# A change to a kernel

A Trainium2 kernel in raw Bass. Each change is traced through the code before it is run; then its result is given, and at the end why.

## The inputs

From the reference program:

~~~python
D_MODEL = 1024
BATCH = 1
SEQ = 1024
DEPTH = 1
N_HEADS = 8
HEAD_DIM = 64
ATT_WIDTH = N_HEADS * HEAD_DIM
PATTERNS = ((128, 1), (512, 4), (2048, 16))
SSM_GROUPS = 16
SSM_GROUP_CH = 16
SSM_WIDTH = SSM_GROUPS * SSM_GROUP_CH
SSM_STATE = 64
D_FF = 2048
CONV_W = 3
IN_WIDTH = 3 * ATT_WIDTH + SSM_WIDTH + 2 * D_MODEL
EPS = 1e-6
NEG_INF = -1e30
CHUNK = 128
A_GROUPS = 8
A_WIDTH = 512
A_HEAD = A_WIDTH // A_GROUPS
B_WIDTH = 512
CONV_WIDTH = 3
C_WIDTH = 512
POOL_WINDOWS = (2, 4, 8, 16)
C_GROUP = C_WIDTH // len(POOL_WINDOWS)
IN_TOTAL = 3 * A_WIDTH + 4 * B_WIDTH + 2 * C_WIDTH + 3 * D_MODEL
RMS_EPS = 1e-6
LN_EPS = 1e-5
_first_inputs = second_inputs
_narrow_inputs = second_inputs
_drawn_inputs = setup_inputs
def setup_inputs(seed=0):
    out = dict(first_inputs(seed))
    for name, value in second_inputs(seed + 1).items():
        if name != "x":
            out[name + "_2"] = value
    return out
def setup_inputs(seed=0):
    import zlib
    import numpy as np
    out = dict(_drawn_inputs(seed))
    spreads = {}
    factors = {'g_mix': 8.0,
     'b_gate': 8.0,
     'a_re': 64.0,
     'a_im': 46.8,
     'log_dt': 55.544,
     'b_re': 64.0,
     'b_im': 57.88,
     'c_re': 64.0,
     'c_im': 58.752,
     'b_glu': 8.0,
     'g_ffn': 5.034,
     'b_conv': 7.328}
    for name, (base, spread) in spreads.items():
        noise = np.random.default_rng([zlib.crc32(name.encode()), seed]).standard_normal(out[name].shape)
        drawn = base * np.exp(spread * noise) if base else spread * noise
        out[name] = __import__('jax').numpy.asarray(drawn.astype(out[name].dtype))
    for name, factor in factors.items():
        out[name] = (out[name] * factor).astype(out[name].dtype)
    return out
~~~

## The kernel

This version passes the check below. Parts that the changes do not touch are left out, as marked.

~~~python
from contextlib import ExitStack, contextmanager
import numpy as np
import concourse.bass as bass
from concourse import mybir
ACT = mybir.ActivationFunctionType
ALU = mybir.AluOpType
F32 = mybir.dt.float32
F32R = mybir.dt.float32r
P = 128
T = 1024
D = 1024
KD = D // P
HALF = 512
NB = 256
HEADS, HD = 8, 64
# ... lines 16 to 21 left out
CHUNK = 8
NCH = T // CHUNK
LOGC = 3
FF = 2048
CONV = 3
W2 = 512
K2 = W2 // P
# ... lines 29 to 33 left out
MASKED = -1e30
N_US, N_QKV, N_GATE, N_PROJ, N_OUT, N_FFN = 0, 1, 7, 15, 19, 23
N_V2, N_S, N_P, N_WO, N_END = 55, 57, 85, 97, 101
# ... lines 37 to 42 stand in the diff
UNITS = ([(kind, 0, p) for p in range(1, 8) for kind in ("fa", "fv")]
         + [("gate", g, j) for g in range(2) for j in range(4)]
         + [("xc", 0, 0), ("zc", 0, 0), ("gate", 2, 0), ("xc", 0, 1), ("gate", 2, 1), ("zc", 0, 1), ("gate", 2, 2)]
# ... lines 46 to 49 left out
UNIT_OF = {u: n for n, u in enumerate(UNITS)}
# ... lines 51 to 59 left out
PREP_STEPS = 24
S5_DVE = dict(zeros_ready=1, krylov_ready=2, ct_ready=4, read_out_ready=5, bu_read=6, x_ready=8, y_read=9, y_gated=11, y_low=13)
S5_ACT = dict(dt_ready=1, turn_ready=3, drive_ready=4, taps_ready=6, yc_ready=7, y_active=9, sig_ready=11, y_high=13)
def unit_of(i):
    return N_F + i if i < NF else N_S + i - NF
def blocks_before(n):
    return min(max(n - N_F, 0), NF) + min(max(n - N_S, 0), NS - NF)
def units_before(n):
# ... lines 68 to 74 stand in the diff
    return sum(KIND[i] == "gate" for i in range(n % 2, n + 1, 2))
ROWS_A = dict(b_ada=48, g_mix=8, b_gate=16, g_ffn=8, b_conv=16, c=8, a_re=8, a_im=8, d_skip=2, b_glu=2,
# ... lines 77 to 79 left out
    at, out = 0, {}
# ... lines 81 to 84 left out
AHEAD = 3
# ... lines 86 to 122 left out
def build(nc, a, out):
    ctx = ExitStack()
    with ctx:
        base = -(-nc.sbuf_base // 512) * 512
        kib = 1024
        def at(name, shape, offset, dt=F32):
            return nc.alloc_sbuf_tensor_at(name, shape, dt, offset=base + offset)
        fence = ctx.enter_context(nc.sbuf_tensor("fence", [P, (nc.sbuf_top - base) // 4], F32))
        act_h = at("act_h", [P, KD, T], 0, F32R)
        act_l = at("act_l", [P, KD, T], 32 * kib, F32R)
        w_h = at("w_h", [P, 2, KD, NB], 64 * kib, F32R)
        w_l = at("w_l", [P, 2, KD, NB], 80 * kib, F32R)
        in2_h = at("in2_h", [P, 4, T], 96 * kib, F32R)
        in2_l = at("in2_l", [P, 4, T], 112 * kib, F32R)
        raw = at("raw", [P, 2, KD, NB], 128 * kib)
# ... lines 138 to 148 left out
        mod = keep("mod", [P, 48])
# ... lines 150 to 153 left out
        late = spot[0]
# ... lines 155 to 181 left out
        h_t = at("h_t", [P, KD, T], 160 * kib)
# ... lines 183 to 241 left out
        two, three = 159 * kib, 191 * kib
        assert spot[0] <= two, spot[0] / kib
        vg = at("vg", [P, QB, W2], three)
        merged = at("merged", [P, KD, T], two)
        w7_h = at("w7_h", [P, NPRE, KD // 2, P], 64 * kib, F32R)
        w7_l = at("w7_l", [P, NPRE, KD // 2, P], 80 * kib, F32R)
        sums_s = at("sum1", [P, KD // 2, P], 78 * kib), at("sum2", [P, KD // 2, P], 94 * kib)
        sums_f = at("sum1_f", [P, KD // 2, P], late), at("sum2_f", [P, KD // 2, P], late + 2 * kib)
        tsum = [at("tb12", [P, KD // 2, 4, HALF], 96 * kib, F32R), at("tb34", [P, KD // 2, 4, HALF], two, F32R)]
        tsum_f = [at("tb12_f", [P, KD // 2, 4, HALF], 96 * kib), at("tb34_f", [P, KD // 2, 4, HALF], two)]
        quads = at("quads", [P, 2, KD, T], 0)
# ... lines 253 to 258 stand in the diff
        o_sq = at("o_sq", [P, LAST_C * P], 96 * kib)
        o_ssq = at("o_ssq", [P, 5, QB], 104 * kib)
        tiles = [(h, qb) for h in range(HEADS) for qb in range(QB - 1, -1, -1)]
        NT = len(tiles)
        NH = QB
        STAGED = 5
# ... lines 265 to 278 left out
        ps = ctx.enter_context(nc.psum_tensor("ps", [P, 4, T], F32))
# ... lines 280 to 285 left out
        f_d = nc.dram_tensor("f_scratch", [2, 2 * KD, P, T], F32).ap()
# ... lines 287 to 306 left out
        def pair(name, n=2):
            return [ctx.enter_context(nc.semaphore(f"{name}{i}")) for i in range(n)]
        ada_in, w_in_, ws_in = pair("ada_in"), pair("w_in"), pair("ws_in")
# ... lines 310 to 312 left out
        x_in, dt_in = pair("x_in", QB // 2), ctx.enter_context(nc.semaphore("dt_in"))
        ada0_in, x2_out = pair("ada0_in", len(ADA_PARTS)), pair("x2_out")
        c_in = ctx.enter_context(nc.semaphore("c_in"))
        f_out, h2_out = (s["s5_in"], 16 * 7), (s["s5_store"], 16 * (3 + 2 * CHUNK))
        f_in = (s["u_in"], 16 * CHUNK), (s["s5_load"], 16 * (CHUNK + 2))
        h2_back = (s["y_in"], 16 + 64), (s["y_spill"], 64), (s["vec_in"], 32)
        hs_in, sg_in, op_in, g2_out, sig_in = x_in[0:3], x_in[3], ada0_in[4], ada0_in[0:2], ada0_in[2:4]
# ... lines 320 to 322 left out
        def later(count):
            return 32 + count
        def beyond(sem, count):
# ... lines 326 to 333 stand in the diff
        def col_a(name, j=0, n=1):
            return cols_a[:, at_a[name] + j:at_a[name] + j + n]
        def col_b(name, j=0, n=1):
            return cols_b[:, at_b[name] + j:at_b[name] + j + n]
        def weights(name, col, n=NB, row=0, k=KD):
            w = a[name][0]
            return w[row:row + k * P, :].rearrange("(k p) n -> p k n", p=P)[:, :, col]
        def raw_of(n):
            return raw[:, 0 if N_GATE + 1 < n < N_PROJ + 2 else n % 2]
        def slot(i):
            return ps[:, i, :]
# ... lines 345 to 348 left out
        def bank_of(n, name):
            i = 4 * (n % 2) + "abed".index(name)
# ... lines 351 to 356 stand in the diff
            return h_streams[b][:]
        def first_of(c):
            return tsum_f[0][:, c // 2, 2 * (c % 2), :]
        def second_of(c):
            return tsum_f[0][:, c // 2, 2 * (c % 2) + 1, :]
        def quarter_of(i):
            return i // 2, slice(HALF * (i % 2), HALF * (i % 2) + HALF)
# ... lines 364 to 399 left out
        def _(sp):
# ... lines 401 to 410 left out
            def first(k, col):
                sp.dma_start(raw[:, k, :, :], weights("w_in", bass.ds(col, NB))).then_inc(w_in_[k], 16)
            def first_chunks(lo, hi, done):
                sp.dma_start(raw[:, 0, lo:hi, :],
                             weights("w_in", bass.ds(3 * ATT, NB), row=lo * P, k=hi - lo)).then_inc(done, 16)
# ... lines 416 to 422 left out
            sp.dma_start(h_d[KD - 2:KD].rearrange("c p t -> p c t"), h_t[:, KD - 2:KD, :]).then_inc(h_top_out[0], 16)
            first(1, 0)
            for m, name in enumerate(("b_re", "b_im")):
                sp.dma_start(b_in[:, m], a[name][0].rearrange("(t g) n c -> (g n) t c", g=2)).then_inc(s["s5_in"], 16)
            for m, name in enumerate(("c_re", "c_im")):
# ... lines 428 to 430 left out
            sp.dma_start(w_glu[:], a["w_glu"][0].rearrange("(k p) n -> p k n", p=P)).then_inc(s["s5_in"], 16)
            sp.dma_start(h_d[0:KD - 2].rearrange("c p t -> p c t"), h_t[:, 0:KD - 2, :]).then_inc(s["h_out"], 16)
# ... lines 433 to 439 stand in the diff
                else:
                    sp.wait_ge(s["w_split"], splits_before(n - 1))
                sp.sem_inc(s["passed"], 1)
                sp.dma_start(raw_of(n)[:, 0:kc, :],
                             weights(name, bass.ds(col, NB), row=row, k=kc)).then_inc(w_in_[k], 16)
# ... lines 445 to 489 left out
            def head(h):
                e, row = h % 2, slice(HD * (h % 2), HD * (h % 2) + HD)
# ... lines 492 to 608 left out
            def load_down(j):
                n, q = N_D + j, j // 4
                load(n, n % 2, "w_down", j % 4 * NB, row=q * W2, kc=K2)
# ... lines 612 to 616 left out
            def f_back(q, hl, dst, tok=slice(0, T)):
                sp.dma_start(dst.bitcast(F32), f_d[hl, 4 * q:4 * q + 4, :, tok].rearrange("c p t -> p c t"))\
                  .then_inc(f_in[q % 2][0], 16)
            for j in range(4):
                load_up(j)
            for n in range(NF):
# ... lines 623 to 626 left out
                if n == NF - 1:
                    sp.wait_ge(*beyond(f_out, 32 * (KD - 1)))
                    for th in range(2):
                        sp.wait_ge(s["prod_done"], NPRE * n + 1 + th)
# ... lines 631 to 633 left out
                elif KIND[n] == "fa":
                    f_store(UNITS[n][2] - 1)
            sp.wait_ge(s["prod_done"], NPRE * (NF - 1) + 5)
            sp.wait_ge(*beyond(h2_out, 32))
            def h_back2(i, c):
                sp.dma_start(h_t[:, c, :], h2_d[c].rearrange("c p t -> p c t")).then_inc(h2_back[i][0], 16)
            for i in range(2):
                h_back2(i, slice(2 * i, 2 * i + 2))
            load_down(2)
# ... lines 643 to 650 stand in the diff
                load_down(j)
# ... lines 652 to 664 stand in the diff
            for h in range(2):
                for c in range(K2):
# ... lines 667 to 788 left out
        def _(pool):
# ... lines 790 to 818 left out
                pool_step = Steps(pool, s["staged"])
# ... lines 820 to 853 left out
            stage_step = Steps(pool, s["staged"])
# ... lines 855 to 891 left out
            def unit_weights(i):
                n = unit_of(i)
                w = raw[:, n % 2]
                w11, w12, w21, w22 = (w[:, k:KD:2, P * h:P * h + P] for h in range(2) for k in range(2))
                sum1, sum2 = sums_f if i < NF else sums_s
                pool.wait_ge(w_in_[n % 2], 16 * (n // 2 + 1))
                if i:
                    pool.wait_ge(s["w7_done"], NPRE * i)
                    pool.wait_ge(s["sum_done"], 4 * i)
                if i == NF:
                    pool.wait_ge(s["gemm"], units_before(N_V2) + 3)
                nc.gpsimd.tensor_tensor(sum1[:], w21, w22, ALU.add).then_inc(s["sum_done"], 1)
                pool.wait_ge(s["sum_done"], 4 * i + 1)
                nc.gpsimd.tensor_tensor(sum2[:], sum1[:], w11, ALU.subtract).then_inc(s["sum_done"], 1)
                nc.gpsimd.tensor_tensor(w21, w11, w21, ALU.subtract).then_inc(s["sum_done"], 1)
                pool.wait_ge(s["sum_done"], 4 * i + 3)
                for o, x in enumerate((sum2[:], w11, sum1[:], w22, w21, w12, w12)):
                    if o == 6:
                        pool.wait_ge(s["w7_done"], NPRE * i + 6)
                        nc.gpsimd.tensor_tensor(w12, w12, sum2[:], ALU.subtract).then_inc(s["sum_done"], 1)
                        pool.wait_ge(s["sum_done"], 4 * i + 4)
                    pool.wait_ge(s["w7_high"], NPRE * i + o + 1)
                    nc.gpsimd.tensor_tensor(w7_l[:, SLOTS[o]], x, w7_h[:, SLOTS[o]].bitcast(F32), ALU.subtract)\
                      .then_inc(s["w7_done"], 1)
            def single_behind(n, m, i, kc):
                pool.wait_ge(s["prod_done"], NPRE * (i - 1) + (5 if m else 2))
# ... lines 918 to 926 stand in the diff
                late_half_first(n)
            for i in range(NF, NS):
# ... lines 929 to 952 left out
        def _(pe):
# ... lines 954 to 970 left out
            def product_pair(slots, k, kc, high, low, ready, base=0, split=None, head=None, within={}):
                for c in range(kc):
# ... lines 973 to 985 left out
                    for i in range(4):
# ... lines 987 to 992 left out
                        for p, (w, x) in enumerate(((w_h, high), (w_h, low), (w_l, high))):
                            last = nc.tensor.matmul(slot(slots[cg])[:, tok], w[:, k, c, P * cg:P * cg + P], x[:, c, tok],
                                                    start=(c == 0 and p == 0), stop=(c == kc - 1 and p == 2),
                                                    skip_group_check=True)
                        if c == kc - 1 and i % 2:
                            last.then_inc(s["gemm"], 1)
            def rows_chunk(dst, k, t0, t, c):
                tok = slice((t0 + t) * P, (t0 + t + 1) * P)
                for p, (w, x) in enumerate(((w_h, act_h), (w_h, act_l), (w_l, act_h))):
                    last = nc.tensor.matmul(dst[:, NB * t:NB * t + NB], x[:, c, tok], w[:, k, c, :],
                                            start=(c == 0 and p == 0), stop=(c == KD - 1 and p == 2),
                                            skip_group_check=True)
# ... lines 1005 to 1010 left out
            def split_done(n):
                pe.wait_ge(s["w_split"], splits_before(n) + 1)
# ... lines 1013 to 1224 left out
            def values(u):
# ... lines 1226 to 1240 left out
                for j in range(2):
                    first, second = 4 * u + 2 * j, 4 * u + 2 * j + 1
# ... lines 1243 to 1294 left out
            for cg in range(2):
                product(slot(2 + cg), 0, cg, KD, act_h, act_l).then_inc(s["gemm"], 1)
            for th in range(2):
                for u in range(4):
                    if th == 0:
                        split_done(N_OUT + 2 + u // 2)
# ... lines 1301 to 1306 left out
                    product_half(slot(u), 1 - u // 2, u % 2, KD, act_h, act_l, th, after=after)\
                        .then_inc(s["gemm"] if th else s["first_half"], 1)
            def seventh(n, o, bank, high, low, first, ready=None):
# ... lines 1310 to 1316 stand in the diff
                                                skip_group_check=True)
                last.then_inc(s["prod_done"], 1)
            def quarter_tokens(x, odd, th):
                return lambda c: x[:, 2 * c + odd, HALF * th:HALF * th + HALF]
            def sums(i, hl):
                return lambda c: tsum[i // 2][:, c, 2 * (i % 2) + hl, :]
# ... lines 1323 to 1328 left out
            def unit(n, early=0):
                fresh = n in (0, NF)
# ... lines 1331 to 1390 left out
            product_half(slot(0), 1, 0, KD, act_h, act_l, 1, each=s["u_ready"], base=U_FFN + KD).then_inc(s["gemm"], 1)
            product_half(slot(1), 1, 1, KD, act_h, act_l, 1).then_inc(s["gemm"], 1)
            product_half(slot(2), 0, 0, KD, act_h, act_l, 1).then_inc(s["gemm"], 1)
            product(slot(3), 0, 1, KD, act_h, act_l).then_inc(s["gemm"], 1)
            for n in range(NF):
                unit(n)
            def down_half(dst, q, cg, k, th, rest=None, after={}):
                tok = slice(HALF * th, HALF * th + HALF)
                for c in range(K2):
                    if rest is not None and c == K2 // 2:
                        split_done(rest)
                    high, low = down_operand(q, c, tok)
                    for p, (w, x) in enumerate(((w_h, high), (w_h, low), (w_l, high))):
                        last = nc.tensor.matmul(dst[:, tok], w[:, k, c, P * cg:P * cg + P], x,
                                                start=(c == 0 and p == 0), stop=(c == K2 - 1 and p == 2))
# ... lines 1406 to 1418 stand in the diff
                    else:
                        pe.wait_ge(s["down_read"], AHEAD + 8 * q + u - 3)
# ... lines 1421 to 1426 stand in the diff
                for u in range(4, KD):
                    n = N_D + 12 + u // 2
                    after = {}
                    if th == 0:
                        if u == 4:
                            pe.wait_ge(s["down_read"], AHEAD + 8 * 3 + 1)
# ... lines 1433 to 1442 left out
            def rows_of(h, b, t):
                bank = V2_BANKS[h][t]
                return ps[:, bank // 2, HALF * (bank % 2) + NB * b:HALF * (bank % 2) + NB * b + NB]
            def rows_tile(h, b, t, c):
                tok = slice((4 * h + t) * P, (4 * h + t + 1) * P)
                for p, (w, x) in enumerate(((w_h, act_h), (w_h, act_l), (w_l, act_h))):
                    last = nc.tensor.matmul(rows_of(h, b, t), x[:, c, tok], w[:, 1 - b, c, :],
                                            start=(c == 0 and p == 0), stop=(c == KD - 1 and p == 2),
                                            skip_group_check=True)
# ... lines 1452 to 1494 left out
            def branch_product(m, cg):
                dst = slot(2 * (m % 2) + cg)
                for th in range(2):
                    for c in range(K2):
                        high, low = operand(m // 4, c, th)
# ... lines 1500 to 1565 left out
        def _(act):
# ... lines 1567 to 1771 left out
            def weights_high(i, o):
                n = unit_of(i)
                w = raw[:, n % 2]
                w11, w12, w21, w22 = (w[:, k:KD:2, P * h:P * h + P] for h in range(2) for k in range(2))
                sum1, sum2 = sums_f if i < NF else sums_s
                src, need = ((sum2[:], 2), (w11, 0), (sum1[:], 2), (w22, 0), (w21, 3), (w12, 0), (w12, 4))[o]
                act.wait_ge(w_in_[n % 2], 16 * (n // 2 + 1))
                if need:
                    act.wait_ge(s["sum_done"], 4 * i + need)
                if i == 0:
                    act.wait_ge(s["gemm"], units_before(N_FFN) + (2 if o < 3 else 4))
                elif i == NF:
                    act.wait_ge(s["gemm"], units_before(N_V2) + (3 if o < 3 else 4))
                else:
                    act.wait_ge(s["prod_done"], NPRE * (i - 1) + o + 1)
                A.activation(w7_h[:, SLOTS[o]], src, ACT.Copy).then_inc(s["w7_high"], 1)
            def part(n, i, func, sem, dst=None):
                if i == 0:
                    act.wait_ge(s["prod_done"], NPRE * n + 6)
                    act.wait_ge(s["r_done"], n + 1)
                    A.activation(dst if dst is not None else quad(n, 0), bank_of(n, "a"), func).then_inc(s["c11_act"], 1)
                    act.wait_ge(s["c11_act"], n + 1 - units_of(TIMES_FIRST, n))
                    return
                act.wait_ge(s["c_done"], 3 * n + {3: 1, 2: 2, 1: 3}[i])
# ... lines 1796 to 1802 stand in the diff
                if o == 0:
                    act.wait_ge(s["prod_done"], NPRE * n + 2)
                    if n not in (0, 1, NF, NF + 1):
                        act.wait_ge(*released(n - 2))
                    A.activation(quad(n, 0), bank_of(n, "a"), ACT.Copy).then_inc(s["p_copied"], 1)
                else:
                    act.wait_ge(s["prod_done"], NPRE * n + 3)
                    A.activation(quad(n, 3), bank_of(n, "e"), ACT.Copy).then_inc(s["p_copied"], 1)
            def conv_first(p, cg):
                c = 2 * p + cg
                if p:
                    act.wait_ge(*beyond(f_out, 32 * p))
# ... lines 1815 to 1840 left out
            for n in range(NF):
# ... lines 1842 to 1879 left out
                if kind == "fa":
                    act.wait_ge(*row_free(n))
                    part(n, 0, ACT.Copy, None, r3[:, 0, 0:HALF])
# ... lines 1883 to 1887 left out
                    f_high(p, 1)
                if more:
# ... lines 1890 to 1895 stand in the diff
                A.activation(slot(c % 4)[:, tok] if c else acc[:], h_t[:, c, tok], ACT.Square).then_inc(s["sq_ready"], 1)
            def h_out2(half):
                act.wait_ge(s["down_read"], AHEAD + 24 + (12 if half else 4))
                act.dma_start(x2_d[4 * half:4 * half + 4].rearrange("c p t -> p c t"), h_t[:, 4 * half:4 * half + 4, :])\
                   .then_inc(x2_out[half], 16)
            def root2(th, src):
                act.wait_ge(s["sums_ready"], 3 + th)
                A.activation(stat[:, 0, 4 * th:4 * th + 4], src, ACT.Sqrt, scale=1.0 / D, bias=eps_sq[:])\
# ... lines 1904 to 1913 left out
            norm_high(U_IN2, slice(0, HALF), lambda c: norm_buf[c % 2], None,
                      {1: lambda: square2(5, 1), 3: lambda: square2(6, 1), 5: lambda: square2(7, 1)},
                      place=first_of)
# ... lines 1917 to 1945 left out
            for n in range(NF, NS):
# ... lines 1947 to 1969 left out
                def place(i):
# ... lines 1971 to 2004 left out
        def _(dve):
# ... lines 2006 to 2218 left out
                v.tensor_copy(prob_t_of(t)[:, 0:HALF], slot(2)[:, 0:HALF]).then_inc(s["ptc0"], 1)
# ... lines 2220 to 2329 left out
            def add_square(c, th=None):
# ... lines 2331 to 2334 left out
                src = sq[:, c % 2, tok] if c < 4 else slot(c % 4)[:, tok]
# ... lines 2336 to 2360 left out
            sum_step = Steps(dve, s["t_sum"])
            def token_sums(phase, b):
                first, x11, x12, x21, x22 = tsum_f[1], *(tsum_f[0][:, b, i, :] for i in range(4))
                t3, t4 = first[:, b, 1, :], first[:, b, 3, :]
                if phase:
                    dve.wait_ge(x2_out[b // 2], 16)
                else:
                    dve.wait_ge(*beyond(h2_out, 32))
                sum_step(v.tensor_tensor(t3, x22, x12, ALU.subtract))
                sum_step(v.tensor_tensor(x12, x12, x11, ALU.subtract))
# ... lines 2371 to 2377 stand in the diff
                if n not in (0, 1, NF, NF + 1):
                    dve.wait_ge(*released(n - 2))
                dve.wait_ge(s["prod_done"], NPRE * n + 2)
                dve.wait_ge(s["p_copied"], 2 * n + 1)
                v.tensor_tensor(quad(n, 1), bank_of(n, "b"), quad(n, 0), ALU.add).then_inc(s["q_done"], 1)
            def out_of(n, i):
                if KIND[n] in ROWS_FIRST:
                    cg, tok = quarter_of(i)
                    return r3[:, cg, tok]
                return quad(n, i)
            def middle(n):
                dve.wait_ge(s["prod_done"], NPRE * n + 5)
# ... lines 2390 to 2397 left out
            def last_sum(n):
                dve.wait_ge(s["prod_done"], NPRE * n + 7)
# ... lines 2400 to 2415 left out
            def conv_rest(p, cg):
                dve.wait_ge(s["acc_ready"], 2 * p + 2 - cg)
                a, row = r3[:, cg, :], r3[:, 2 + cg, :]
                for j in range(1, CONV):
                    ins = v.scalar_tensor_tensor(row[:, j:T], a[:, 0:T - j], col_b("w_conv", j * (FF // P) + 2 * p + cg), row[:, j:T],
# ... lines 2421 to 2466 left out
                if kind == "fv":
                    multiplied(n, 2, 1, last=True)
# ... lines 2469 to 2475 stand in the diff
                        dve.wait_ge(*beyond(h2_back[u // 2], 16))
                    if u == 0:
                        dve.wait_ge(s["down_read"], AHEAD + 8 * q)
                    v.scalar_tensor_tensor(h_t[:, u, :], slot(u % 4), mod[:, 5 * KD + u:5 * KD + u + 1], h_t[:, u, :],
                                           ALU.mult, ALU.add).then_inc(s["down_read"], 1)
                    if last and u == 1:
                        dve.wait_ge(s["sq_ready"], 13)
# ... lines 2483 to 2488 stand in the diff
                 .then_inc(s["sq_used"], 1)
            def add_squares(c):
# ... lines 2491 to 2498 left out
            def residual2(u, th):
# ... lines 2500 to 2502 left out
                else:
                    dve.wait_ge(s["gemm"], base_d + 8 * 3 + u + 1)
                v.scalar_tensor_tensor(h_t[:, u, tok], slot(u % 4)[:, tok], mod[:, 5 * KD + u:5 * KD + u + 1], h_t[:, u, tok],
                                       ALU.mult, ALU.add).then_inc(s["down_read"], 1)
            def root_on_diagonal(count, row, cols, d):
# ... lines 2508 to 2515 stand in the diff
            step(v.tensor_scalar(final_sq[:], final_sq[:], RMS_EPS, None, ALU.add))
            quarter(3, True)
# ... lines 2518 to 2533 left out
            dve.wait_ge(s["gemm"], units_before(N_V2))
# ... lines 2535 to 2545 left out
            def normalised_rows(tiles):
# ... lines 2547 to 2550 left out
                for t in tiles:
# ... lines 2552 to 2554 left out
                    ins = v.tensor_tensor(vg[:, t, :], vg[:, t, :], ln_b[:], ALU.add)
# ... lines 2556 to 2566 left out
            def window_sums(c, levels):
# ... lines 2568 to 2575 left out
                for j in levels:
                    h = 2**j
                    src, dst = r3[:, 3 - j % 2 if j else c % 2, :], r3[:, 2 + j % 2, :]
                    step(v.tensor_copy(dst[:, 0:h], src[:, 0:h]))
                    step(v.tensor_tensor(dst[:, h:T], src[:, h:T], src[:, 0:T - h], ALU.add))
            def windows(c):
                x, src = r3[:, c % 2, :], r3[:, 2 + c % 2, :]
# ... lines 2583 to 2600 left out
            def gated_rows(n, row):
                kinds = ("z", "zb", "zc")
                dve.wait_ge(s["c11_act"], n + 1 - units_of(TIMES_FIRST, n))
                for i, (q, count) in enumerate(((0, 0), (3, 1), (2, 2), (1, 3))):
                    if count:
                        dve.wait_ge(s["z_act"], 3 * (units_of(kinds, n) - 1) + count)
                    ins = times(n, row, q)
# ... lines 2608 to 2769 left out
~~~

## The check

Each version is built for the chip and then run in the instruction-level simulator with its race detector on. The run must end, and the outputs must be finite and agree with the reference within bounds. A version can fail by a data race, a semaphore race, a deadlock, NaN or inf, wrong values, a read of memory that it has not written, or a refusal by the build. The simulator fills memory that was never written with NaN and refuses most reads of bytes that still belong to an earlier tile.

## Change 1, to the kernel above

~~~diff
--- before.py
+++ after.py
@@ -37,6 +37,7 @@
 N_F = N_FFN + 2
 NF = 14
 N_D = N_F + NF
+N_DB, DB = N_D + 4, 4
 NS, NPRE = NF + N_P - N_S, 7
 SLOTS = (4, 5, 6, 0, 1, 2, 3)
 T_ORDER = (2, 0, 1, 3)
@@ -68,7 +69,7 @@
     n -= blocks_before(n)
     return 2 * n if n <= N_PROJ else 30 + 4 * (n - N_PROJ) if n <= N_OUT else 2 * n + 8
 def splits_before(n):
-    return n - blocks_before(n)
+    return n - blocks_before(n) - min(max(n - N_DB, 0), DB)
 def units_of(kinds, n):
     return sum(k in kinds for k in KIND[:n + 1])
 def same_side(n):
@@ -253,6 +254,7 @@
         h_streams = [at(f"h_stream{b}", [P, 2, HALF], (68 + 8 * b) * kib) for b in range(4)]
         diag_f = at("diag_f", [P, QB // 2, P], 192 * kib)
         r3 = at("r3", [P, 4, T], three)
+        block_quads = at("block_quads", [P, 2, 4, HALF], three)
         y_t = at("y_t", [P, KD, T], 160 * kib)
         o_row = at("o_row", [P, 2, D], 192 * kib)
         g_row = at("g_row", [P, D], 200 * kib)
@@ -326,8 +328,11 @@
             return sem[0], sem[1] + count
         rden_out, rden_in, rden_ready, o_norm = (s["const_in"], 16), (s["h_out"], 16), (s["colt_read"], 1), (s["c_ready"], 6)
         h_top_out, y_back = (s["y_in"], 0), (s["y_in"], 16)
+        block_low, block_high, block_sum = (s["staged"], PREP_STEPS + STAGED * HEADS), (s["p_ready"], NT), (s["pt1"], NT // 2)
+        block_prod, block_copy, block_step = (s["s_ready"], NT), (s["ptshort"], NT // 2), (s["ptc0"], NT // 2)
+        f_first = (s["y_spill"], 64 + 16)
         w_first, wst_masked = (s["wst_masked"], 0), (s["wst_masked"], 2)
-        op_ready = (op_in, later(64)), beyond(f_in[0], 64 + 32 + 32), (op_in, later(64 + 32))
+        op_ready = (op_in, later(64)), beyond(f_in[0], 64 + 64 + 32 + 32), (op_in, later(64 + 32))
         at_a, n_a = places(ROWS_A)
         at_b, n_b = places(ROWS_B)
         assert n_a == P
@@ -351,6 +356,26 @@
             return ps[:, i // 2, HALF * (i % 2):HALF * (i % 2) + HALF]
         def extra_of(n):
             return slot(2 * (n % 2) + 1)
+        def block_weights(n):
+            w = raw[:, n % 2]
+            w11, w12, w21, w22 = (w[:, k:K2:2, P * h:P * h + P] for h in range(2) for k in range(2))
+            return w11, w12, w21, w22, *(w[:, K2 + i, :].rearrange("p (b n) -> p b n", b=2) for i in range(4))
+        def block_sources(n):
+            w11, w12, w21, w22, sum1, less1, sum2, less2 = block_weights(n)
+            return sum2, w11, sum1, w22, less1, w12, less2
+        def block_place(w, n, o):
+            return w[:, n % 2, o, :].rearrange("p (b n) -> p b n", b=2)
+        def block_bank(j, name):
+            i = 4 * (j % 2) + "abed".index(name)
+            return ps[:, i // 2, HALF * (i % 2):HALF * (i % 2) + HALF]
+        def block_quad(j, i):
+            return block_quads[:, j % 2, i, :]
+        def block_part(b, k):
+            return 4 * b + 2 * k + 1
+        def block_tokens(hl, i, b):
+            if i < 2:
+                return tsum[0][:, 2 * b + i, hl, :]
+            return (act_h, act_l)[hl][:, 4 * b + 1 if i == 2 else 4 + 2 * b, HALF:T]
         def quad(n, i):
             return quads[:, n % 2, 2 * i, HALF:T]
         def h_stream(b):
@@ -433,7 +458,9 @@
             for sem in [s[n] for n in RAISED] + gate_out:
                 sp.sem_inc(sem, AHEAD)
             def load(n, k, name, col, row=0, kc=KD):
-                if N_F <= n - 2 < N_D or N_S <= n - 2 < N_P:
+                if N_DB <= n - 2 < N_DB + DB:
+                    sp.wait_ge(*beyond(block_low, NPRE * (n - 2 - N_DB + 1)))
+                elif N_F <= n - 2 < N_D or N_S <= n - 2 < N_P:
                     sp.wait_ge(s["w7_done"], NPRE * blocks_before(n - 1))
                 elif N_GATE + 1 < n < N_PROJ + 2:
                     sp.wait_ge(s["w_split"], splits_before(n))
@@ -643,8 +670,10 @@
             f_store(KD - 1)
             load_down(3)
             sp.wait_ge(s["prod_done"], NPRE * NF)
-            for hl in range(2):
-                f_back(1, hl, (act_h, act_l)[hl][:, 1:KD:2, :])
+            for b, done in enumerate((f_first[0], f_in[1][0])):
+                for hl in range(2):
+                    sp.dma_start((act_h, act_l)[hl][:, 4 * b + 1:4 * b + 4:2, :].bitcast(F32),
+                                 f_d[hl, 4 + 2 * b:6 + 2 * b].rearrange("c p t -> p c t")).then_inc(done, 16)
             sp.wait_ge(*beyond(f_out, 32 * KD))
             h_back2(2, slice(4, KD))
             for j in range(4, 7):
@@ -652,13 +681,19 @@
             base_d = units_before(N_D)
             sp.wait_ge(s["gemm"], base_d + KD)
             sp.wait_ge(s["x_used"], NF // 2)
-            for hl in range(2):
-                f_back(2, hl, (act_h, act_l)[hl][:, 0:KD:2, :])
-            load_down(7)
-            sp.wait_ge(s["gemm"], base_d + KD + 1)
+            def f_third(c, tok):
+                for hl in range(2):
+                    sp.dma_start((act_h, act_l)[hl][:, 2 * c:2 * c + 3:2, tok].bitcast(F32),
+                                 f_d[hl, 8 + c:10 + c, :, tok].rearrange("c p t -> p c t")).then_inc(f_in[0][0], 16)
+            f_third(0, slice(0, T))
+            f_third(2, slice(0, HALF))
+            for j in range(7, 10):
+                load_down(j)
+            sp.wait_ge(s["gemm"], base_d + 2 * KD)
+            f_third(2, slice(HALF, T))
             for hl in range(2):
                 f_back(3, hl, (in2_h, in2_l)[hl][:])
-            for j in range(8, 16):
+            for j in range(10, 16):
                 load_down(j)
             sp.dma_start(ln_g[:], a["ln_g_2"].partition_broadcast(P).rearrange("p a n -> p (a n)")).then_inc(s["late_in"], 16)
             sp.dma_start(ln_b[:], a["ln_b_2"].partition_broadcast(P).rearrange("p a n -> p (a n)")).then_inc(s["late_in"], 16)
@@ -918,9 +953,17 @@
                 split(n, n % 2, 16 * (n // 2 + 1), None, kc)
             for i in range(NF):
                 unit_weights(i)
+            def block_lows(j):
+                n = N_DB + j
+                for o, x in enumerate(block_sources(n)):
+                    pool.wait_ge(*beyond(block_high, NPRE * j + o + 1))
+                    nc.gpsimd.tensor_tensor(block_place(w_l, n, o), x, block_place(w_h, n, o).bitcast(F32), ALU.subtract)\
+                      .then_inc(block_low[0], 1)
             for j in range(16):
                 if j < 2:
                     single_behind(N_D + j, j, NF, K2)
+                elif N_DB <= N_D + j < N_DB + DB:
+                    block_lows(N_D + j - N_DB)
                 else:
                     single(N_D + j, K2)
             for n in (N_V2, N_V2 + 1):
@@ -1310,7 +1353,7 @@
                 pe.wait_ge(s["w7_done"], NPRE * n + o + 1)
                 for c in range(KD // 2):
                     if ready is not None:
-                        pe.wait_ge(s["t_low"], (16 if n >= NF else 0) + 4 * c + ready)
+                        pe.wait_ge(s["t_low"], (24 if n >= NF else 0) + 4 * c + ready)
                     for p, (w, x) in enumerate(((w7_h, high), (w7_h, low), (w7_l, high))):
                         last = nc.tensor.matmul(bank_of(n, bank), w[:, SLOTS[o], c, :], x(c),
                                                 start=(first and c == 0 and p == 0), stop=(c == KD // 2 - 1 and p == 2),
@@ -1406,13 +1449,52 @@
                     if c in after:
                         after[c]()
                 return last
-            for q in range(4):
-                for u in range(4 if q == 3 else KD):
+            def block_product(j, o, bank, high, low, first, ready=None):
+                n = N_DB + j
+                pe.wait_ge(*beyond(block_low, NPRE * j + o + 1))
+                for b in range(2):
+                    if ready is not None:
+                        pe.wait_ge(s["t_low"], 16 + 4 * b + ready)
+                    for p, (w, x) in enumerate(((w_h, high), (w_h, low), (w_l, high))):
+                        last = nc.tensor.matmul(block_bank(j, bank), w[:, n % 2, o, P * b:P * b + P], x(b),
+                                                start=(first and b == 0 and p == 0), stop=(b == 1 and p == 2),
+                                                skip_group_check=True)
+                if o < NPRE - 1:
+                    last.then_inc(block_prod[0], 1)
+                else:
+                    last.then_inc(s["gemm"], 2)
+            def block_plain(x, k, th):
+                return lambda b: x[:, block_part(b, k), HALF * th:HALF * th + HALF]
+            def block_sums(i, hl):
+                return lambda b: block_tokens(hl, i, b)
+            def block_unit(j):
+                def bank_free(drained, step):
+                    if j < 2:
+                        pe.wait_ge(s["down_read"], AHEAD + 2 * j + drained)
+                    else:
+                        pe.wait_ge(*beyond(block_step, 9 * (j - 2) + step))
+                fresh = j == 0
+                bank_free(5, 2)
+                block_product(j, 0, "b", block_sums(1, 0), block_sums(1, 1), True, 3 if fresh else None)
+                bank_free(5, 7)
+                block_product(j, 1, "a", block_plain(act_h, 0, 0), block_plain(act_l, 0, 0), True)
+                bank_free(6, 8)
+                block_product(j, 2, "e", block_sums(0, 0), block_sums(0, 1), True, 2 if fresh else None)
+                bank_free(6, 4)
+                block_product(j, 3, "d", block_sums(3, 0), block_sums(3, 1), True, 4 if fresh else None)
+                pe.wait_ge(*beyond(block_step, 9 * j + 1))
+                block_product(j, 4, "b", block_sums(2, 0), block_sums(2, 1), False, 1 if fresh else None)
+                pe.wait_ge(*beyond(block_copy, 2 * j + 1))
+                block_product(j, 5, "a", block_plain(act_h, 1, 0), block_plain(act_l, 1, 0), False)
+                pe.wait_ge(*beyond(block_copy, 2 * j + 2))
+                block_product(j, 6, "e", block_plain(act_h, 1, 1), block_plain(act_l, 1, 1), False)
+            def plain_quarter(q, units):
+                for u in units:
                     n = N_D + 4 * q + u // 2
                     if u % 2 == 0:
                         split_done(n)
                     if u == 0:
-                        pe.wait_ge(*beyond(f_in[q % 2], 32 + 32 * (q // 2) + (0 if q % 2 else 32)))
+                        pe.wait_ge(*beyond(f_in[q % 2], 64))
                     if q == 0 and u < 4:
                         pe.wait_ge(s["c_done"], 3 * (NF - 1 + u // 2))
                         c11_out(NF - 2 + u // 2)
@@ -1421,6 +1503,22 @@
                     for th in range(2):
                         last = down_half(slot(u % 4), q, u % 2, n % 2, th)
                     last.then_inc(s["gemm"], 1)
+            plain_quarter(0, range(KD))
+            for j in range(DB):
+                block_unit(j)
+            for th in range(2):
+                pe.wait_ge(*beyond(f_in[0], 64 + 64 + 32 * th))
+                for u in range(4):
+                    n = N_D + 8 + u // 2
+                    if th == 0:
+                        if u % 2 == 0:
+                            split_done(n)
+                        pe.wait_ge(*beyond(block_step, 9 * (2 + u // 2) + 7 + u % 2))
+                    last = down_half(slot(u), 2, u % 2, n % 2, th)
+                    if th:
+                        last.then_inc(s["gemm"], 1)
+            plain_quarter(2, range(4, KD))
+            plain_quarter(3, range(4))
             def spread(count, dst, d):
                 everywhere(count, dst, d).then_inc(s["rstd_ready"], 1)
             for th in range(2):
@@ -1796,7 +1894,7 @@
                 A.activation(dst if dst is not None else quad(n, i), quad(n, i), func).then_inc(sem, 1)
             def sums_high(phase, b):
                 for j, i in enumerate(T_ORDER):
-                    act.wait_ge(s["t_sum"], 16 * phase + 4 * b + (1, 2, 4, 4)[j])
+                    act.wait_ge(s["t_sum"], 28 * phase + 4 * b + (1, 2, 4, 4)[j])
                     A.activation(tsum[i // 2][:, b, 2 * (i % 2), :], tsum_f[i // 2][:, b, 2 * (i % 2) + 1, :], ACT.Copy)\
                      .then_inc(s["t_high"], 1)
             def copies(n, o):
@@ -1890,6 +1988,36 @@
                     weights_high(n + 1, 6)
             for cg in range(2):
                 f_high(KD - 1, cg)
+            def block_sums_high(b):
+                for j, i in enumerate(T_ORDER):
+                    act.wait_ge(s["t_sum"], 16 + 6 * b + (3, 4, 6, 6)[j])
+                    A.activation(block_tokens(0, i, b), block_tokens(1, i, b).bitcast(F32), ACT.Copy).then_inc(s["t_high"], 1)
+            def block_weights_high(j):
+                n = N_DB + j
+                act.wait_ge(w_in_[n % 2], 16 * (n // 2 + 1))
+                for o, x in enumerate(block_sources(n)):
+                    if (3, 0, 1, 0, 2, 0, 4)[o]:
+                        act.wait_ge(*beyond(block_sum, 4 * j + (3, 0, 1, 0, 2, 0, 4)[o]))
+                    if j < 2 or o == NPRE - 1:
+                        act.wait_ge(s["gemm"], units_before(n - 1))
+                    else:
+                        act.wait_ge(*beyond(block_prod, (NPRE - 1) * (j - 2) + o + 1))
+                    A.activation(block_place(w_h, n, o), x, ACT.Copy).then_inc(block_high[0], 1)
+            def block_copies(j):
+                if j < 2:
+                    act.wait_ge(*beyond(f_out, 32 * KD))
+                for i, (bank, place, step) in enumerate((("a", 0, 2), ("e", 3, 5))):
+                    act.wait_ge(*beyond(block_prod, (NPRE - 1) * j + 2 + i))
+                    if j >= 2:
+                        act.wait_ge(*beyond(block_step, 9 * (j - 2) + step))
+                    A.activation(block_quad(j, place), block_bank(j, bank), ACT.Copy).then_inc(block_copy[0], 1)
+            for b in range(2):
+                block_sums_high(b)
+            block_weights_high(0)
+            for j in range(DB):
+                block_copies(j)
+                if j + 1 < DB:
+                    block_weights_high(j + 1)
             def square2(c, th=None):
                 tok = slice(0, T) if th is None else slice(HALF * th, HALF * th + HALF)
                 act.wait_ge(s["down_read"], AHEAD + 24 + c + 1 + (4 if th else 0))
@@ -2371,7 +2499,7 @@
                 sum_step(v.tensor_tensor(x22, x22, x12, ALU.subtract))
                 sum_step(v.tensor_tensor(t4, x22, x21, ALU.subtract))
                 for j, i in enumerate(T_ORDER):
-                    dve.wait_ge(s["t_high"], 16 * phase + 4 * b + j + 1)
+                    dve.wait_ge(s["t_high"], 24 * phase + 4 * b + j + 1)
                     v.tensor_tensor(tsum[i // 2][:, b, 2 * (i % 2) + 1, :], tsum_f[i // 2][:, b, 2 * (i % 2) + 1, :],
                                     tsum[i // 2][:, b, 2 * (i % 2), :].bitcast(F32), ALU.subtract).then_inc(s["t_low"], 1)
             def from_first(n):
@@ -2469,7 +2597,72 @@
             for cg in range(2):
                 f_low(KD - 1, cg)
             base_d = units_before(N_D)
-            def quarter(q, last):
+            def block_token_sums(b):
+                dve.wait_ge(*beyond(f_in[1] if b else f_first, 32))
+                x11, x12, x21, x22 = (tsum_f[0][:, 2 * b + k, th, :] for k in range(2) for th in range(2))
+                t3, t4 = quads[:, 1, 4 * b + 1, HALF:T], quads[:, 1, 4 + 2 * b, HALF:T]
+                for k in range(2):
+                    row = block_part(b, k)
+                    ins = v.tensor_tensor(tsum_f[0][:, 2 * b + k, 0:2, :].rearrange("p h t -> p (h t)"),
+                                          act_h[:, row, :].bitcast(F32), act_l[:, row, :].bitcast(F32), ALU.add)
+                    if k:
+                        sum_step(ins)
+                    else:
+                        ins.then_inc(s["t_sum"], 1)
+                        sum_step.n += 1
+                sum_step(v.tensor_tensor(t3, x22, x12, ALU.subtract))
+                sum_step(v.tensor_tensor(x12, x12, x11, ALU.subtract))
+                sum_step(v.tensor_tensor(x22, x22, x12, ALU.subtract))
+                sum_step(v.tensor_tensor(t4, x22, x21, ALU.subtract))
+            def block_tokens_low(b):
+                for j, i in enumerate(T_ORDER):
+                    dve.wait_ge(s["t_high"], 16 + 4 * b + j + 1)
+                    low = block_tokens(1, i, b)
+                    v.tensor_tensor(low, low.bitcast(F32), block_tokens(0, i, b).bitcast(F32), ALU.subtract).then_inc(s["t_low"], 1)
+            def block_weight_sums(j):
+                n = N_DB + j
+                w11, w12, w21, w22, sum1, less1, sum2, less2 = block_weights(n)
+                dve.wait_ge(w_in_[n % 2], 16 * (n // 2 + 1))
+                v.tensor_tensor(sum1, w21, w22, ALU.add).then_inc(block_sum[0], 1)
+                v.tensor_tensor(less1, w11, w21, ALU.subtract).then_inc(block_sum[0], 1)
+                dve.wait_ge(*beyond(block_sum, 4 * j + 1))
+                v.tensor_tensor(sum2, sum1, w11, ALU.subtract).then_inc(block_sum[0], 1)
+                dve.wait_ge(*beyond(block_sum, 4 * j + 3))
+                v.tensor_tensor(less2, w12, sum2, ALU.subtract).then_inc(block_sum[0], 1)
+            def block_out(j):
+                def done(ins):
+                    ins.then_inc(block_step[0], 1)
+                def onto(i, src):
+                    cg, tok = quarter_of(i)
+                    c = 2 * j + cg
+                    done(v.scalar_tensor_tensor(h_t[:, c, tok], src, mod[:, 5 * KD + c:5 * KD + c + 1], h_t[:, c, tok],
+                                                ALU.mult, ALU.add))
+                dve.wait_ge(*beyond(block_prod, (NPRE - 1) * j + 2))
+                dve.wait_ge(*beyond(block_copy, 2 * j + 1))
+                done(v.tensor_tensor(block_quad(j, 1), block_bank(j, "b"), block_quad(j, 0), ALU.add))
+                dve.wait_ge(*beyond(block_prod, (NPRE - 1) * j + 5))
+                done(v.tensor_tensor(block_quad(j, 2), block_bank(j, "b"), block_quad(j, 0), ALU.add))
+                dve.wait_ge(*beyond(block_copy, 2 * j + 2))
+                dve.wait_ge(*beyond(block_step, 9 * j + 2))
+                done(v.tensor_tensor(block_quad(j, 3), block_quad(j, 2), block_quad(j, 3), ALU.add))
+                done(v.tensor_tensor(block_quad(j, 2), block_quad(j, 2), block_bank(j, "d"), ALU.subtract))
+                dve.wait_ge(*beyond(block_step, 9 * j + 3))
+                onto(3, block_quad(j, 3))
+                dve.wait_ge(*beyond(block_step, 9 * j + 4))
+                onto(2, block_quad(j, 2))
+                dve.wait_ge(*beyond(block_prod, (NPRE - 1) * j + 6))
+                onto(0, block_bank(j, "a"))
+                dve.wait_ge(s["gemm"], base_d + KD + 2 * j + 2)
+                done(v.tensor_tensor(block_quad(j, 1), block_bank(j, "e"), block_quad(j, 1), ALU.add))
+                dve.wait_ge(*beyond(block_step, 9 * j + 8))
+                onto(1, block_quad(j, 1))
+                if j + 2 < DB:
+                    block_weight_sums(j + 2)
+                dve.wait_ge(*beyond(block_step, 9 * j + 9))
+                dve.sem_inc(s["down_read"], 2)
+            behind_first = {0: lambda: block_token_sums(0), 1: lambda: block_tokens_low(0), 2: lambda: block_token_sums(1),
+                            3: lambda: block_tokens_low(1), 4: lambda: block_weight_sums(0), 5: lambda: block_weight_sums(1)}
+            def quarter(q, last, behind={}):
                 for u in range(4 if last else KD):
                     dve.wait_ge(s["gemm"], base_d + 8 * q + u + 1)
                     if q == 0 and u in (0, 2, 4):
@@ -2483,6 +2676,8 @@
                         v.tensor_scalar(acc[:], acc[:], final_sq[:, 0:1], None, ALU.mult).then_inc(s["sq_used"], 1)
                     if last and u >= 1:
                         add_squares(u)
+                    if u in behind:
+                        behind[u]()
             def add_scaled(c, th, src):
                 tok = slice(0, T) if th is None else slice(HALF * th, HALF * th + HALF)
                 v.scalar_tensor_tensor(acc[:, tok], src, final_sq[:, c:c + 1], acc[:, tok], ALU.mult, ALU.add)\
@@ -2508,8 +2703,11 @@
                 dve.wait_ge(s["std_ready"], count)
                 step(v.reciprocal(stat[:, row, cols], stat[:, row - 1, cols]))
                 on_diagonal(d, stat[:, row, cols])
-            for q in range(3):
-                quarter(q, False)
+            quarter(0, False, behind_first)
+            dve.wait_ge(s["down_read"], AHEAD + KD)
+            for j in range(DB):
+                block_out(j)
+            quarter(2, False)
             dve.wait_ge(*beyond(f_out, 32 * KD))
             step(v.tensor_tensor(gain2[:], col_b("g_final", 0, KD), col_b("norm_g_2", 0, KD), ALU.mult))
             step(v.tensor_tensor(final_sq[:], col_b("g_final", 0, KD), col_b("g_final", 0, KD), ALU.mult))
~~~

### Trace

1. Hunks in order.
 - Constants: `N_DB = N_D + 4`, `DB = 4`; `splits_before` drops four entries.
 - New view `block_quads` [P,2,4,512] F32 at `three`.
 - Semaphore aliases `block_low`, `block_high`, `block_sum`, `block_prod`, `block_copy`, `block_step`, `f_first`; `op_ready` is raised by 64.
 - Helpers for weights in `raw`, PSUM half-slots and operands in `tsum[0]`, `act_h`, `act_l`.
 - SP: a new wait in `load`; quarter 1 comes back in two parts, quarter 2 through `f_third`, quarter 3 later.
 - Pool: `block_lows`. PE: `t_low` base 24, `block_unit`, reordered quarters.
 - ACT: `t_sum` base 28, `block_sums_high`, `block_weights_high`, `block_copies`.
 - DVE: `t_high` base 24, token sums, weight sums, `block_out`, and work behind quarter 0.

2. Are the phase bases right? `block_token_sums` makes 2 row sums and 4 differences, so 6 per b and 12 for both: 16+12=28. `block_sums_high` makes 4 per b: 16+8=24. `block_tokens_low` makes the same 8 for `t_low`. All three new constants agree.

3. Token sums, b=0. The reads are `act_h[:,1]`, `act_l[:,1]`, then row 3, after `f_first` has both 16s. The results go to `tsum_f[0][:,0:2,0:2,:]`: x11=(0,0), x12=(0,1), x21=(1,0), x22=(1,1). Step 3 writes t3 to `act_l[:,1,HALF:T]`, whose old value was read in step 1; x12 is no longer a plain operand, because `block_plain` uses row 1 th 0, row 3 th 0 and row 3 th 1. ACT overwrites x11 after step 4 (its last reader) and x21 after step 6. The waits `(3,4,6,6)` in order `(2,0,1,3)` match. For b=1 the rows are 5, 7 and t4 in row 6; the `quads` rows line up with `act_l` (offset 32 KiB). The placement of quarter 0, in `down_operand`, is left out, so its overlap with slots 0:2 cannot be proved here.

4. `f_in[0]`: 64 for quarter 0, `f_third(0, full)` gives 96, `f_third(2, first half)` gives 128, the second half 160. PE waits 128 for th 0 and 160 for th 1. The next two loads reach 192 = 64+64+32+32, as `op_ready` says. `f_in[1]`: 32 for b=1, then 64 with quarter 3, which is what `plain_quarter(3)` awaits. These counts close.

5. Weights, j=0. `block_sources` = sum2 (3), w11, sum1 (1), w22, less1 (2), w12, less2 (4). The DVE increments are sum1, less1, sum2, less2, so the needs match. `less1` is read only by ACT and Pool; the sums sit in `raw` rows 4 to 7, outside the `kc=K2` load. `load` for n-2 in the block waits `block_low` at 7(n-2-N_DB+1), so `raw` is not overwritten before its last low. Same-engine dependent sums have waits, as the Trainium skill asks for VectorE read-after-write in "VectorE: DVE Perf Modes".

6. PSUM. j=0 uses half-slots 0..3 (slots 0 and 1), j=1 slots 2 and 3. In unit 0, "b" (slot 0, second half) and "a" wait `down_read` AHEAD+5, after u=4 has read slot 0; "e" and "d" wait AHEAD+6, after u=5 has read slot 1. For j=2, "b" waits step 2, "a" step 7, "e" step 8, "d" step 4, each being the last reader of that bank in `block_out`. Product 4 accumulates on "b" after step 1, a synchronised read in the middle of a group. Banks close.

7. `gemm` rises 2 per unit on the last product: base_d+8+2j+2 is what `block_out` waits. `down_read` rises 2 per unit, 8 in all, so quarter 2 starts at AHEAD+16, as before.

8. Who else owns the bytes of `block_quads`? `two, three = 159 * kib, 191 * kib`, so `block_quads` spans 191 KiB + 2*4*512*4 = 16 KiB, thus 191..207. `h_t = at("h_t", [P, KD, T], 160 * kib)` spans 8*1024*4 = 32 KiB, thus 160..192. The ranges share the 1 KiB at 191..192. Chunk 7 of `h_t` is 188..192, so the shared bytes are `h_t[:, 7, 768:1024]`. On the other side they are `block_quads[:, 0, 0, 0:256]`, which is `block_quad(0, 0)` and `block_quad(2, 0)`.

9. Is `h_t` live then? `h_back2(2, slice(4, KD))` brings chunks 4..7 back after `f_out` reaches 32*KD, which is when `r3`, at the same 191 KiB, is drained. `quarter(0)` at u=7 does `h_t[:, 7, :] = slot(3)*mod + h_t[:, 7, :]` over all 1024 tokens. `quarter(2)` and `residual2` need the chunk again, and `h_out2(1)` stores it. Chunk 7 is therefore live throughout the block, unlike during the `r3` phases, when the residual is in DRAM.

10. Is the ACT write ordered against the u=7 update? `block_copies(0)` waits `f_out` 32*KD and `block_prod` 2, then writes `block_quad(0, 0)`. Product 1 required `down_read` AHEAD+5, i.e. u=4 only. Its weight lows need `block_sum`, issued behind u=4; product 0's token lows (`t_low` 16+4+3) are issued behind u=3. ACT's `block_weights_high(0)` also needs `w_in_`, `gemm` and `block_sum` 4 only. PE has passed quarter 0's u=7 matmuls, but DVE's read and write for u=7 carries `down_read` AHEAD+8, which nothing on this path awaits. The pair ACT write / DVE read-write on `h_t[:, 7, 768:1024]` has no order.

11. Does the DMA at least come first? DVE waits `h2_back[2]` at u=4, and ACT's copy follows `down_read` AHEAD+5 through PE, so the load is ordered; only DVE's u=7 is loose. If u=7 does finish first, ACT still replaces 256 tokens of the residual with a product quadrant. `block_out(2)` has its copy at step 2 and repeats the overwrite. `block_unit(1)` and (3) use `block_quads[:, 1]`, 199..207, clear of `h_t`.

12. Could the overlap be refused at build? `at` places tensors by explicit offset, and many views overlap on purpose (`r3` and `h_t` already). No refusal follows from the printed lines.

13. Weighing. The counts for tokens, weights, PSUM and DMA agree. The one fault found is the 1 KiB overlap of `block_quads` with live `h_t` chunk 7. It gives an unordered ACT write against DVE's u=7 access in unit 0, and wrong residual values on either order. The race is met first, with the race detector on; wrong values would be the result if the detector did not speak. Forecast: a data race in SBUF.

Verdict before the run: it fails with a data race (chance of passing: 5 in 100).

### Result

The version read memory that it had not written, or went out of bounds.

~~~text
RuntimeError: Attempt to read data for sbuf tensor act_l_50 (id: 8) accessed memory that's potentially conflicting with
  - quads_170 (line 130, 
~~~

## Trying a fix

The message, cut after `(line 130, `, refuses a read through `act_l` of bytes last written through `quads`. `block_token_sums` writes t3 and t4 as `quads[:, 1, 4 * b + 1, HALF:T]` and `quads[:, 1, 4 + 2 * b, HALF:T]`, which lie at 32 KiB, in `act_l`. `block_sums_high` then reads `block_tokens(1, i, b)`; T_ORDER starts at i=2, hence `act_l`. For i=0 and 1 it likewise reads `tsum[0]` where `tsum_f[0]` wrote, and `block_tokens_low` repeats both. The repair must read each sum by its writer's name; writing fp32 sums into the F32R tensors is avoided. Steps 8 to 10 rightly found `block_quads` over live `h_t` chunk 7. After quarter 0, entries 2 and 3 of `tsum_f[0]` offer 16 KiB; the quarter 3 load must then wait for the last `block_step`.

~~~diff
--- before.py
+++ after.py
@@ -255,5 +255,4 @@
         diag_f = at("diag_f", [P, QB // 2, P], 192 * kib)
         r3 = at("r3", [P, 4, T], three)
-        block_quads = at("block_quads", [P, 2, 4, HALF], three)
         y_t = at("y_t", [P, KD, T], 160 * kib)
         o_row = at("o_row", [P, 2, D], 192 * kib)
@@ -370,5 +369,5 @@
             return ps[:, i // 2, HALF * (i % 2):HALF * (i % 2) + HALF]
         def block_quad(j, i):
-            return block_quads[:, j % 2, i, :]
+            return tsum_f[0][:, i, 2 + j % 2, :]
         def block_part(b, k):
             return 4 * b + 2 * k + 1
@@ -377,4 +376,8 @@
                 return tsum[0][:, 2 * b + i, hl, :]
             return (act_h, act_l)[hl][:, 4 * b + 1 if i == 2 else 4 + 2 * b, HALF:T]
+        def block_sum_source(i, b):
+            if i < 2:
+                return tsum_f[0][:, 2 * b + i, 1, :]
+            return quads[:, 1, 4 * b + 1 if i == 2 else 4 + 2 * b, HALF:T]
         def quad(n, i):
             return quads[:, n % 2, 2 * i, HALF:T]
@@ -692,4 +695,5 @@
             sp.wait_ge(s["gemm"], base_d + 2 * KD)
             f_third(2, slice(HALF, T))
+            sp.wait_ge(*beyond(block_step, 9 * DB))
             for hl in range(2):
                 f_back(3, hl, (in2_h, in2_l)[hl][:])
@@ -1992,5 +1996,5 @@
                 for j, i in enumerate(T_ORDER):
                     act.wait_ge(s["t_sum"], 16 + 6 * b + (3, 4, 6, 6)[j])
-                    A.activation(block_tokens(0, i, b), block_tokens(1, i, b).bitcast(F32), ACT.Copy).then_inc(s["t_high"], 1)
+                    A.activation(block_tokens(0, i, b), block_sum_source(i, b), ACT.Copy).then_inc(s["t_high"], 1)
             def block_weights_high(j):
                 n = N_DB + j
@@ -2619,5 +2623,5 @@
                     dve.wait_ge(s["t_high"], 16 + 4 * b + j + 1)
                     low = block_tokens(1, i, b)
-                    v.tensor_tensor(low, low.bitcast(F32), block_tokens(0, i, b).bitcast(F32), ALU.subtract).then_inc(s["t_low"], 1)
+                    v.tensor_tensor(low, block_sum_source(i, b), block_tokens(0, i, b).bitcast(F32), ALU.subtract).then_inc(s["t_low"], 1)
             def block_weight_sums(j):
                 n = N_DB + j
~~~

Every sum is now read under the name that wrote it, and the matmul operands keep F32R writers. The quadrants no longer touch `h_t`; they are first written after a block product, hence after quarter 0's matmuls, and the sums occupy only entries 0 and 1. SP waits for 36 steps before loading quarter 3, and those steps need no later load, so no cycle follows. Left-out operand placements and semaphore users could still hide another fault, so confidence is moderate. Chance of passing: 66 in 100.

The patched version passed the check.

The run confirms the two mends together; neither was tested alone, and the patched version was not run on a chip. The overlap with `h_t` is cured, while the renamed reads leave addresses and values as they were. That entries 2 and 3 had no other user rests partly on left-out lines. The added wait delays quarter 3's load until `block_out(3)` is done. "keep F32R writers" is too wide: DMAs load `act_h` through `.bitcast(F32)`.

## Why change 1 failed

Two rules bear on this case, and the message reports a breach of the first alone. The first comes from the check: most reads of bytes must go under the tensor that last wrote them. Before the change, the kernel's `sums_high` kept it by reading `tsum_f` and writing `tsum`. By the code, a chip would read the same ordered bytes, so the reported fault would harm nothing there (not run).

The second is that scratch may share bytes only with data that is dead. `r3` at the same offset was protected because the upper chunks of `h_t` came back from DRAM only after `f_out` reached its last count.

The trace in hindsight. Step 3 went wrong. It followed t3 "to `act_l[:,1,HALF:T]`", though the code writes it through `quads`. It noted that the rows line up and took equal addresses as enough. It never compared the writer's name with ACT's operand `block_tokens(1, i, b)`. The existing `sums_high` showed the convention.

Steps 8 to 10 hold on a recount. The overlap is real by the printed offsets and would damage the residual on a chip too (not run). One name in step 11 is wrong: the repeated overwrite is made by ACT's `block_copies(2)`, not by `block_out(2)`.

ACT issues `block_sums_high` before `block_copies(0)`, so step 13 was false in saying that the race is met first. The refused read comes before it. Step 12 considered overlapping views only as a build question and left out the simulator's ownership check.

To carry over. When a change writes scratch values through one of several tensors placed over the same SBUF bytes, match the name of each read to the name of the last write, as well as the addresses and waits. A bitcast keeps the name of its tensor: the refused read is reported under `act_l`, although it is written with `.bitcast(F32)`. Check also that whatever else owns the bytes is dead for the whole time.
